# A change to a kernel

A Trainium2 kernel in raw Bass. Each change is traced through the code before it is run; then its result is given, and at the end why.

## The inputs

From the reference program:

~~~python
D_MODEL = 1024
BATCH = 1
SEQ = 512
DEPTH = 2
DEC_BATCH = 8
DEC_SEQ = 8
PAST_LEN = 2048
PAGE_SIZE = 128
N_MIXERS = 2
N_MLSTM = (DEPTH + 1) // 2
N_SWA = DEPTH // 2
MLSTM_HEADS = 4
MLSTM_DV = D_MODEL // MLSTM_HEADS
MLSTM_DK = MLSTM_DV // 2
MLSTM_CHUNK = 64
SWA_HEAD_DIM = 64
SWA_HEADS = D_MODEL // SWA_HEAD_DIM
SWA_KV_HEADS = 4
SWA_GROUP = SWA_HEADS // SWA_KV_HEADS
WINDOW = 128
ROT_DIM = SWA_HEAD_DIM // 4
ROPE_THETA = 500000.0
D_FF = 2816
CONV_W = 3
EPS = 1e-6
kernel_name = 'hybrid_mlstm_swa_convglu_step'
_drawn_inputs = setup_inputs
def setup_inputs(seed: int = 0) -> dict:
    key = jax.random.key(seed)
    ks = jax.random.split(key, 24)
    f32 = jnp.float32
    nrm = lambda k, shape, s: jax.random.normal(k, shape, f32) * s
    w_buf = min(WINDOW, PAST_LEN)
    mlstm_in_width = 2 * MLSTM_HEADS * MLSTM_DK + 2 * MLSTM_HEADS * MLSTM_DV + 2 * MLSTM_HEADS
    swa_in_width = (SWA_HEADS + 2 * SWA_KV_HEADS) * SWA_HEAD_DIM
    b_gates = jnp.concatenate([
        nrm(ks[0], (N_MLSTM, MLSTM_HEADS), 0.1),
        3.0 + nrm(ks[1], (N_MLSTM, MLSTM_HEADS), 0.1)], axis=-1)
    return {
        'x_prompt': nrm(ks[2], (BATCH, SEQ, D_MODEL), 1.0),
        'x_sample': nrm(ks[3], (DEC_BATCH, DEC_SEQ, D_MODEL), 1.0),
        'state_mlstm_C': nrm(ks[4], (N_MLSTM, DEC_BATCH, MLSTM_HEADS, MLSTM_DK, MLSTM_DV), 0.1),
        'state_mlstm_n': nrm(ks[5], (N_MLSTM, DEC_BATCH, MLSTM_HEADS, MLSTM_DK), 0.5),
        'state_mlstm_m': nrm(ks[6], (N_MLSTM, DEC_BATCH, MLSTM_HEADS), 1.0),
        'cache_swa_k': nrm(ks[7], (N_SWA, DEC_BATCH, w_buf, SWA_KV_HEADS, SWA_HEAD_DIM), 1.0),
        'cache_swa_v': nrm(ks[8], (N_SWA, DEC_BATCH, w_buf, SWA_KV_HEADS, SWA_HEAD_DIM), 1.0),
        'state_ffn_conv': nrm(ks[9], (DEPTH, DEC_BATCH, CONV_W - 1, D_FF), 1.0),
        'norm_mix': 1.0 + nrm(ks[10], (DEPTH, D_MODEL), 0.02),
        'norm_ffn': 1.0 + nrm(ks[11], (DEPTH, D_MODEL), 0.02),
        'w_mlstm_in': nrm(ks[12], (N_MLSTM, D_MODEL, mlstm_in_width), D_MODEL ** -0.5),
        'b_mlstm_gates': b_gates,
        'mlstm_head_norm': 1.0 + nrm(ks[13], (N_MLSTM, MLSTM_HEADS * MLSTM_DV), 0.02),
        'w_mlstm_out': nrm(ks[14], (N_MLSTM, MLSTM_HEADS * MLSTM_DV, D_MODEL), (MLSTM_HEADS * MLSTM_DV) ** -0.5),
        'w_swa_qkv': nrm(ks[15], (N_SWA, D_MODEL, swa_in_width), D_MODEL ** -0.5),
        'swa_q_norm': 1.0 + nrm(ks[16], (N_SWA, SWA_HEAD_DIM), 0.02),
        'swa_k_norm': 1.0 + nrm(ks[17], (N_SWA, SWA_HEAD_DIM), 0.02),
        'swa_sinks': nrm(ks[18], (N_SWA, SWA_HEADS), 0.5),
        'w_swa_out': nrm(ks[19], (N_SWA, SWA_HEADS * SWA_HEAD_DIM, D_MODEL), (SWA_HEADS * SWA_HEAD_DIM) ** -0.5),
        'w_ffn_up': nrm(ks[20], (DEPTH, D_MODEL, 2 * D_FF), D_MODEL ** -0.5),
        'ffn_conv_w': nrm(ks[21], (DEPTH, CONV_W, D_FF), CONV_W ** -0.5),
        'ffn_conv_b': nrm(ks[22], (DEPTH, D_FF), 0.02),
        'w_ffn_down': nrm(ks[23], (DEPTH, D_FF, D_MODEL), D_FF ** -0.5),
    }
def setup_inputs(seed=0):
    import zlib
    import numpy as np
    out = dict(_drawn_inputs(seed))
    spreads = {}
    factors = {'mlstm_head_norm': 4.544,
     'swa_q_norm': 8.0,
     'swa_k_norm': 2.834,
     'swa_sinks': 64.0,
     'ffn_conv_b': 4.068}
    for name, (base, spread) in spreads.items():
        noise = np.random.default_rng([zlib.crc32(name.encode()), seed]).standard_normal(out[name].shape)
        drawn = base * np.exp(spread * noise) if base else spread * noise
        out[name] = __import__('jax').numpy.asarray(drawn.astype(out[name].dtype))
    for name, factor in factors.items():
        out[name] = (out[name] * factor).astype(out[name].dtype)
    return out
~~~

## The kernel

This version passes the check below. Parts that the changes do not touch are left out, as marked.

~~~python
import concourse.bass as bass
from concourse import mybir
from contextlib import ExitStack
D = 1024
SEQ = 512
NB, TB = 8, 8
NS = NB * TB
T = SEQ + NS
HALF = T // 2
KD = D // 128
FF = 2816
KF = FF // 128
TT = 5
ROWS = [128, 128, 128, 128, NS]
MH, DK, DV = 4, 128, 256
# ... lines 16 to 58 left out
CONST = [("ident", 128), ("ones", 128), ("eps", 1), ("sel", 4 * 128), ("cmask", 128), ("bmask", NS), ("blk", NB),
# ... lines 60 to 70 left out
NFIRST = COFF["sel"][0]
def build(nc, I, O):
# ... lines 73 to 75 left out
    with ctx:
# ... lines 77 to 101 left out
        three = sb("three", [128, TT * DV + T])
        sqsum, rstd = three[:, 0:T], three[:, TT * DV:]
# ... lines 104 to 119 left out
        vM = sb("vM", [128, TT, MH, DV + 1], into=ph)
        so = sb("so", [128, 4, T], into=ph)
        C0 = sb("C0", [128, 2, NB, DV], into=ph)
# ... lines 123 to 126 left out
        sel16 = sb("sel16", [68, 4 * 128], bf16, into=ph)
# ... lines 128 to 148 left out
        Cst = sb("Cst", [128, 2, 4, DV + 1], into=ph)
        w4 = sb("w4", [128, 2, SEQ], into=ph)
        ws64 = sb("ws64", [NS, MH, NS], into=ph)
        wsP = sb("wsP", [NS, MH, 128], into=ph)
        qr = sb("qr", [128, 2, SEQ - 128], into=ph)
# ... lines 154 to 162 left out
        ftok = three[:, 0:TT * DV].rearrange("p (a b) -> p a b", a=TT)
        stat = sb("stat", [128, 4, TT], into=ph)
# ... lines 165 to 170 left out
        both = ExitStack()
# ... lines 172 to 219 left out
        val1 = C[:, COFF["sel"][0]:COFF["sel"][0] + T]
# ... lines 221 to 228 left out
        PS = ctx.enter_context(nc.psum_tensor("PS", [128, 8, 512], f32))
# ... lines 230 to 256 left out
        hsem = {s: sem("head_" + s) for s in ("r", "d", "s", "ss", "es", "ws", "nraw", "nq", "q", "e", "w", "kwm", "u", "c", "num", "cs", "csi",
# ... lines 258 to 282 left out
        def split_act(act, n, freed=None, inc=1):
            num, slot, turn = n
# ... lines 285 to 287 left out
            elif not (isinstance(num, int) and num < RING):
                act.wait_ge(unit_used, num - (RING - 1))
            nc.scalar.activation(wH[:, slot, :], stage[:, slot, :], ACT.Copy, scale=WSCALE).then_inc(hi_ready, inc)
        def split_dve(dve, n, inc=1):
            num, slot, turn = n
            dve.wait_ge(hi_ready, num + inc)
# ... lines 294 to 323 left out
        def down_bank(g, bank=None):
            p, j = divmod(g, BLOCKS)
            return PS[:, 4 * (p % 2) + (BANK[j] if bank is None else bank), 0:HALF]
        def block_high(act, L, g):
# ... lines 328 to 342 left out
            nc.scalar.activation(blk[:, g % RING, 0, :], WEIGHT[j], ACT.Copy, scale=WSCALE).then_inc(hi_ready, 1)
        def block_low(dve, L, g):
            num = block_num(L, g)
            dve.wait_ge(hi_ready, num + 1)
# ... lines 347 to 368 left out
        def n2_high(act, L, i):
# ... lines 370 to 373 left out
            nc.scalar.activation(sH[:, 0:WQ], stage[:, 1, 0:WQ], ACT.Copy, scale=WSCALE).then_inc(hi_ready, 1)
# ... lines 375 to 378 left out
        def s34_high(act, L, i):
# ... lines 380 to 383 left out
            nc.scalar.activation(sH[:, WQ:3 * WQ], stage[:, 1, :], ACT.Copy, scale=WSCALE).then_inc(hi_ready, 2)
# ... lines 385 to 433 left out
        def keep_block(act, L, g):
# ... lines 435 to 444 left out
            nc.scalar.activation(val[row][:, a:a + HALF], down_bank(g), ACT.Copy).then_inc(ff["copied"], 1)
# ... lines 446 to 484 left out
        def fm_unit(pe, n, ks, xs, out, first, last, k_wait=None, done=True, at=0):
            num, slot, _ = n
            pe.wait_ge(lo_ready, num + 1)
# ... lines 488 to 529 left out
        def act_tile(act, name, i, row, m, buf):
            act.wait_ge(res[name][0], m + 1 + SX[name])
            nc.scalar.activation(zH[:, m, :], xT[:, m, :], ACT.Copy, scale=pd[:, m, row:row + 1]).then_inc(nrm["hi"], 1)
            act.wait_ge(res[name][1], m + 1)
            nc.scalar.activation(ntmp[:, buf, :], xT[:, m, :], ACT.Square).then_inc(nrm["tmp"], 1)
# ... lines 535 to 541 left out
        def pair_scaled(act, L, k):
# ... lines 543 to 546 left out
            for q in range(2):
                m = nc.scalar.activation(zz[:, 2 * q:2 * q + 2, :], halves(xT[:, k + KQ * q, :]), ACT.Copy,
# ... lines 549 to 561 left out
        def t_high(act, L, k):
            act.wait_ge(turned_x["sum"], 4 * L + k + 1)
            nc.scalar.activation(newTH[:, :, k, :], tt4[:, :, :], ACT.Copy).then_inc(turned_x["high"], 1)
# ... lines 565 to 730 left out
        def act_stripe(act, r, a=0, b=4, n=0):
            m, _ = done_order(r)
            act.wait_ge(ytr, r + 1 + n)
            nc.scalar.activation(ytok[:, a:b, 128 * m:128 * (m + 1)],
                                 PS[:, stripe_banks(r, n)[0], 128 * a:128 * b].rearrange("p (a t) -> p a t", t=128),
                                 ACT.Copy).then_inc(yA, 1)
# ... lines 737 to 741 left out
        def act_ffn(act, L):
# ... lines 743 to 756 left out
            def hidden_raw(i):
                act.wait_ge(ff["h32"], KF * L + 2 * i + 2)
                nc.scalar.activation(hidH[:, i, 0:3, :], h4[:, 1:4, :], ACT.Copy).then_inc(mix["raw"], 1)
            def hidden_turned(i):
                act.wait_ge(mix["sum"], KH * L + i + 1)
                nc.scalar.activation(hidH[:, i, 3:7, :], tmix, ACT.Copy).then_inc(mix["high"], 1)
            def keep(i, which):
# ... lines 764 to 767 left out
                nc.scalar.activation(val[row][:, a:a + HALF], up_psum(0), ACT.Copy).then_inc(ff["copied"], 1)
# ... lines 769 to 829 left out
            def norm_tile(r):
                m, adds = done_order(r)
                act.wait_ge(added, adds)
                nc.scalar.activation(zH[:, m, :], xT[:, m, :], ACT.Copy, scale=pd[:, m, 1:2]).then_inc(nrm["hi"], 1)
                act.wait_ge(down_sq, r + 1)
                nc.scalar.activation(ntmp[:, r % 2, :], xT[:, m, :], ACT.Square).then_inc(nrm["tmp"], 1)
            for g in range(PAIRS * BLOCKS):
                p, j = divmod(g, BLOCKS)
                keep_block(act, L, g)
                if L and g == 0:
                    act.wait_ge(ctr, 1)
                    for lay in range(2):
                        nc.scalar.activation(crow[:, lay, :], PS[0:CONV_ROWS, 4 + lay, :], ACT.Copy).then_inc(cin, 1)
# ... lines 843 to 1121 left out
        def group_evac(act, g):
# ... lines 1123 to 1125 left out
            if kind == "cache":
                J, b = divmod(4 * args, NB)
                m = nc.scalar.activation(KcT[:, J, b:b + 4, :], ps, ACT.Copy)
            elif kind == "q":
                c, tt = args
                if tt < 4:
                    m = nc.scalar.activation(qTT[:, c, :, 128 * tt:128 * (tt + 1)], ps, ACT.Copy, scale=qwT[:, 0:1])
                else:
                    m = nc.scalar.activation(qS[:, c, :, :].rearrange("p b (g t) -> p g b t", t=TB),
                                             ps[:, :, 0:NS].rearrange("p g (b t) -> p g b t", t=TB), ACT.Copy,
                                             scale=qwT[:, 0:1])
            else:
                m = nc.scalar.activation(kTT[:, :, 128 * args:128 * args + ROWS[args]], ps[:, 0:2, 0:ROWS[args]],
                                         ACT.Copy)
            m.then_inc(asem["trA"], 1)
        def st_of(x):
            return x % 4 if ITEMS[x][0] >= 0 else 4 + ITEMS[x][1]
        LATE_SPLIT = NI - 1
        DEFERRED = 0
        def late(x):
            return ITEMS[x][0] < 0 or x < DEFERRED
        def lates(x):
            return sum(late(y) for y in range(x))
        def last_late(x):
            return max((y for y in range(x) if late(y)), default=None)
        def qkv_part(c, tt, part):
            src, cols = tm_parts(tt)[part]
            c0 = 512 * QKV[c]
            if c == 0:
                return src, qtok[0:ROWS[tt], tt, c0 + cols.start:c0 + cols.stop], cols
            dst = qtok[0:ROWS[tt], tt, c0:c0 + 512].rearrange("p (g a d) -> p a g d", a=2, d=HD)
            if tt < TT - 1:
                return src.rearrange("p (a g d) -> p a g d", a=2, d=HD), dst, cols
            return src.rearrange("p (g d) -> p g d", d=HD), dst[:, part], cols
        def score_banks(x):
            return 2 * (x % 2)
        def out_of(x):
            n, J, hp = ITEMS[x]
            if n >= 0:
                return (PS[:, 7 if late(x) else 6, 0:256].rearrange("p (a q) -> p a q", a=2),
                        (lambda h: h[:, 4 * J + hp:4 * J + hp + 3:2, 128 * n:128 * (n + 1)]))
            return (PS[:, 7, 0:256].rearrange("p (i k t) -> p i k t", i=4, t=TB),
# ... lines 1168 to 1173 stand in the diff
        def x_tile(a, tt):
            return a[:, :, 128 * tt:128 * tt + ROWS[tt]]
        def x_turned(tt):
            return PS[:, 2 * (tt % 4):2 * (tt % 4) + 2, :].rearrange("p a (k t) -> p (a k) t", t=128)[:, :, 0:ROWS[tt]]
        @block.tensor
        def _(pe):
            pe.wait_ge(dI, 16)
            pe.wait_ge(dD, 16 * 3)
            for k in range(KD):
                m = nc.tensor.transpose(PS[:, 6, 5 * k:5 * (k + 1)], rowsD[:, 128 * k:128 * (k + 1)], ident[0:5, 0:5])
            m.then_inc(pd_tr, 1)
            def keep_busy(tt, bank, n):
                for k in range(n):
                    nc.tensor.transpose(PS[:, bank, 128 * (k % 4):128 * (k % 4 + 1)],
                                        xtok[:, tt, 128 * k:128 * (k + 1)], ident)
            for tt in range(TT):
                if tt == 2:
                    keep_busy(0, 4, 5)
                if tt == 3:
                    pe.wait_ge(pd_in, 1)
                    keep_busy(0, 6, 8)
                if tt == 4:
                    pe.wait_ge(xA, 1)
                    keep_busy(0, 0, 6)
                pe.wait_ge(dX[tt], 16)
                r = ROWS[tt]
                for k in range(KD):
                    m = nc.tensor.transpose(PS[:, 2 * (tt % 4) + k // 4, 128 * (k % 4):128 * (k % 4) + r],
                                            xtok[0:r, tt, 128 * k:128 * (k + 1)], ident[0:r, 0:r])
                m.then_inc(x_tr, 1)
            def first_unit():
                pe.wait_ge(xA, 2)
                pe.wait_ge(lo_ready, 1)
                for hf in range(2):
# ... lines 1208 to 1281 left out
            for c in range(2):
                if c:
                    gate_columns()
                for u in range(4):
                    if c:
                        keys_turn(u)
                    num, slot, _ = unit("v", c, u)
                    pe.wait_ge(lo_ready, num + 1)
# ... lines 1290 to 1292 left out
                        rows = ROWS[tt]
                        for kk in range(2):
                            for a, b in THREE:
                                m = tm_product(tt, (hnH, hnL)[b][:, 2 * u + kk, 128 * tt:128 * tt + rows],
                                               (wH, wL)[a][:, slot, 512 * kk:512 * (kk + 1)],
                                               u == 0 and kk == 0 and (a, b) == THREE[0],
                                               u == 3 and kk == 1 and (a, b) == THREE[2])
                        if tt == TT - 1:
                            m.then_inc(unit_used, 1)
                        elif u == 3:
                            m.then_inc(tile_done["v"], 1)
            keys_turn(4)
            def gate_tile(t):
                if t == 0:
                    pe.wait_ge(gsem["kw"], 4)
                elif t % 2:
                    pe.wait_ge(free["o"], t)
                else:
                    pe.wait_ge(hsem["csi"], t)
                fm_unit(pe, unit("o", t // 4, t % 4), range(KD), normed, pair(3), True, True)
            def sample_weights():
                pe.wait_ge(free["v"], TT + 10)
                pe.wait_ge(gsem["kts"], 1)
                for h in range(MH):
                    nc.tensor.matmul(PS[0:NS, 3, NS * h:NS * (h + 1)], sel16[:, 128 * h:128 * h + NS],
                                     R16[:, SEQ:T], start=(h == 0), stop=False, skip_group_check=True)
                for h in range(MH):
                    nc.tensor.matmul(PS[0:NS, 3, NS * h:NS * (h + 1)], ident16[0:NS, 0:NS], bm16[:, :],
                                     start=False, stop=(h == MH - 1), skip_group_check=True)
                for h in range(MH):
                    m = nc.tensor.matmul(PS[0:NS, 3, 256 + NS * h:256 + NS * (h + 1)], kT[:, h, SEQ:T],
                                         qT[:, h, SEQ:T], start=False, stop=True, skip_group_check=True)
                m.then_inc(hsem["ss"], 1)
                for h in range(MH):
# ... lines 1327 to 1344 stand in the diff
                                 stop=True).then_inc(hsem["d"], 1)
                for i in range(4):
                    m = nc.tensor.matmul(PS[:, 2, 128 * i:128 * (i + 1)], kT[:, h, 128 * i:128 * (i + 1)],
                                         qT[:, h, 128 * i:128 * (i + 1)], start=True, stop=True)
                m.then_inc(hsem["s"], 1)
            def head_states(h, chunks):
                for i in chunks:
                    if i >= 2:
                        pe.wait_ge(hsem["c"], 4 * h + i - 1)
                    elif h:
                        pe.wait_ge(hsem["f"], h)
                    else:
                        pe.wait_ge(hsem["nraw"], 2)
                    nc.tensor.matmul(PS[:, 4 + i % 2, 0:DV + 1], kw[:, i, 128 * h:128 * (h + 1)], vM[:, i, h, :],
                                     start=True, stop=True).then_inc(hsem["u"], 1)
            def head_old_memories(h):
                hb = h % 2
                pe.wait_ge(hsem["q"], h + 1)
                if h == 0:
                    pe.wait_ge(hsem["ws"], 1)
                pe.wait_ge(dC0[hb], 16 * (h // 2 + 1))
                nc.tensor.matmul(PS[:, 3, 0:DV + 1], wsP[:, h, :], vM[0:NS, 4, h, :], start=True, stop=False,
                                 skip_group_check=True)
                nc.tensor.matmul(PS[:, 3, DV:DV + 1], nqP[:, hb, :], ones[:, 0:1], start=False, stop=False,
                                 skip_group_check=True)
                for s in range(2):
                    for g in range(4):
                        nc.tensor.matmul(PS[32 * g:32 * (g + 1), 3, 0:DV], qsP[:, hb, s, 32 * g:32 * (g + 1)],
                                         C0[:, hb, 4 * s + g, :], start=False, stop=(s == 1), skip_group_check=True)
            def head_values(h):
# ... lines 1375 to 1380 stand in the diff
                    nc.tensor.matmul(out, w, vM[:, i, h, 0:DV], start=True, stop=(i == 0), skip_group_check=True)
                    if i:
                        q = qr[:, hb, 128 * (i - 1):128 * i]
                        nc.tensor.matmul(out, q, Cst[:, hb, i - 1, 0:DV], start=False, stop=True,
                                         skip_group_check=True)
                    m = nc.tensor.matmul(nq, w, ones[:, 0:1], start=True, stop=(i == 0), skip_group_check=True)
                    if i:
                        m = nc.tensor.matmul(nq, q, Cst[:, hb, i - 1, DV:DV + 1], start=False, stop=True,
                                             skip_group_check=True)
                m.then_inc(hsem["num"], 1)
            def head_samples(h, rnd):
                if rnd == 0:
                    pe.wait_ge(free["o"], 2 * h + 2)
                    pe.wait_ge(hsem["kwm"], h + 1)
                else:
                    pe.wait_ge(hsem["csi"], 2 * h + 1)
                for i in range(2):
                    for g in range(2):
                        b = 4 * g + 2 * rnd + i
                        m = nc.tensor.matmul(PS[:, 6 + g, 256 * i:256 * (i + 1)], kwm[32 * g:32 * (g + 1), b, :],
                                             vM[32 * g:32 * (g + 1), 4, h, 0:DV], start=True, stop=True)
                m.then_inc(hsem["cs"], 1)
# ... lines 1403 to 1409 stand in the diff
                    for tt in range(4):
                        nc.tensor.transpose(PS[:, long[e], 128 * tt:128 * (tt + 1)],
# ... lines 1412 to 1428 stand in the diff
                head_samples(h, 0)
                head_values(h)
                head_samples(h, 1)
            def mout_part(u, ks, k_wait=None):
                fm_unit(pe, unit("mout", 0, u), ks, gated, pair(MOUT_PAIR[u]), ks[0] == 0, ks[-1] == KD - 1,
                        k_wait=k_wait, done=(ks[-1] == KD - 1), at=ks[0])
            def gated_ready(k):
                pe.wait_ge(hsem["lo"], k + 1)
            pe.wait_ge(res["mout"][0], 2)
            mout_part(0, range(6), gated_ready)
            pe.wait_ge(hsem["csi"], 2 * MH)
            mout_part(1, range(4))
            pe.wait_ge(hsem["f"], MH)
            nc.tensor.transpose(PS[0:36, 3, 2 * DK:3 * DK], nnew[:, :], ident)
            head_turn(MH - 1)
            def mout_half(hf, ks):
                num, slot, _ = unit("mout", 0, 2)
                pe.wait_ge(lo_ready, num + 1)
                for k in ks:
                    for a, b in THREE:
                        m = nc.tensor.matmul(pair(MOUT_PAIR[2])[:, hf, :], (wH, wL)[a][:, slot, 128 * k:128 * (k + 1)],
                                             gated(b, k)[:, HALF * hf:HALF * (hf + 1)],
                                             start=(k == 0 and (a, b) == THREE[0]),
                                             stop=(k == KD - 1 and (a, b) == THREE[2]))
                return m
            mout_part(1, range(4, 6))
            mout_half(0, range(6))
            mout_part(0, range(6, KD), gated_ready)
            mout_part(1, range(6, KD))
            pe.wait_ge(res["mout"][0], 4)
            mout_half(0, range(6, KD))
            pe.wait_ge(hsem["g"], 2 * MH)
            pe.wait_ge(hsem["nin"], 1)
            mout_half(1, range(KD)).then_inc(unit_used, 1)
# ... lines 1463 to 1505 left out
            for c in range(3):
                for u in range(4):
# ... lines 1508 to 1510 left out
                    num, slot, _ = unit("qkv", c, u)
                    pe.wait_ge(lo_ready, num + 1)
# ... lines 1513 to 1690 left out
        def _(act):
# ... lines 1692 to 1695 left out
            def x_high(tt):
                act.wait_ge(nrm["tmp"], tt + 1)
                nc.scalar.activation(x_tile(hnH, tt), x_tile(z32, tt), ACT.Copy).then_inc(nrm["hi"], 1)
            def x_copy(tt):
                nc.scalar.activation(x_tile(xT, tt), x_turned(tt), ACT.Copy).then_inc(xA, 1)
# ... lines 1701 to 1711 left out
            for tt in range(TT):
                x = xtok[0:ROWS[tt], tt, :]
                m = nc.scalar.activation(x, x, ACT.Square, accum_out=xss[0:ROWS[tt], tt:tt + 1])
# ... lines 1715 to 1719 left out
            nc.scalar.activation(gwH[:, :, :], gwS[:, :, :], ACT.Copy, scale=WSCALE).then_inc(gsem["w_hi"], 1)
# ... lines 1721 to 1723 left out
            nc.scalar.activation(halves(rstd[:, :]), pair(3), ACT.Copy).then_inc(nrm["rs"], 1)
# ... lines 1725 to 1736 left out
            nc.scalar.activation(R[:, T:T + RW], R[:, T:T + RW], ACT.Exp).then_inc(gsem["exps"], 1)
            nc.scalar.activation(E1[:, 0:SEQ], GB[:, 0:SEQ], ACT.Exp, scale=-2.0)
            nc.scalar.activation(E1[:, SEQ:].rearrange("p (g s t) -> p s g t", s=4, t=TB)[:, 0:2],
                                 GB[:, SEQ:T].rearrange("p (s g t) -> p s g t", s=2, t=TB), ACT.Exp, scale=-2.0)
            nc.scalar.activation(WS[:, :], WS[:, :], ACT.Exp).then_inc(gsem["rows"], 1)
            for u in range(4):
                split_act(act, ahead(unit("v", 0, u)))
            act.wait_ge(gsem["cols"], 1)
            for j in range(4):
                act.wait_ge(gsem["kt"], j + 1)
                for h in range(MH):
                    m = nc.scalar.activation(kw[:, j, 128 * h:128 * (h + 1)], PS[:, 6 + j % 2, 128 * h:128 * (h + 1)],
                                             ACT.Copy, scale=gcol[:, j, 4 + h:5 + h])
                m.then_inc(gsem["kw"], 1)
                split_act(act, ahead(unit("v", 1, j)))
            act.wait_ge(gsem["kt"], TT)
            nc.scalar.activation(kts[:, :], PS[0:NS, 6, :], ACT.Copy).then_inc(gsem["kts"], 1)
            def gate_sigmoid(t):
                act.wait_ge(hsem["sat"], t + 1)
                o = so[:, t % 4, :]
                link("A", act, nc.scalar.activation(o, o, ACT.Exp))
                link("A", act, nc.scalar.activation(o, o, ACT.Ln, bias=ones[:, 0:1]))
                nc.scalar.activation(o, o, ACT.Exp, scale=-1.0).then_inc(hsem["so"], 1)
                split_act(act, ahead(unit("o", t // 4, t % 4)))
            def head_exps(h):
                hb = h % 2
                act.wait_ge(hsem["d"], h + 1)
                if h >= 2:
                    act.wait_ge(hsem["num"], h - 1)
                for i in range(4):
                    m = nc.scalar.activation(w4[:, hb, 128 * i:128 * (i + 1)], PS[:, 0, 128 * i:128 * (i + 1)],
                                             ACT.Exp, bias=gcol[:, i, h:h + 1])
                m.then_inc(hsem["e"], 1)
            def head_high(h):
# ... lines 1771 to 1782 stand in the diff
                                                 bias=gcol[0:NS, 4, g:g + 1])
                    m.then_inc(hsem["es"], 1)
# ... lines 1785 to 1790 stand in the diff
                    act.wait_ge(hsem["z"], h)
# ... lines 1792 to 1805 stand in the diff
            nc.scalar.activation(nrow[:, :], PS[0:36, 3, 2 * DK:3 * DK], ACT.Copy).then_inc(hsem["nin"], 1)
            act_fm_res(act, "mout", 1, 2, 0)
            act_rstd(act, 1)
            t_high(act, 0, KQ - 1)
            act_ffn(act, 0)
            def column_rstd():
                act.wait_ge(nrm["ps"], 3)
                tall, short = rcol[:, 0:4], rcol[0:NS, 4:5]
                nc.scalar.activation(tall, PS[:, 5, 0:4], ACT.Ln, bias=eps, scale=1.0 / D)
                link("A", act, nc.scalar.activation(short, PS[0:NS, 5, 4:5], ACT.Ln, bias=eps[0:NS, :], scale=1.0 / D))
                nc.scalar.activation(tall, tall, ACT.Exp, scale=-0.5)
                link("A", act, nc.scalar.activation(short, short, ACT.Exp, scale=-0.5))
                nc.scalar.activation(tall, tall, ACT.Copy, scale=1.0 / WSCALE)
                nc.scalar.activation(short, short, ACT.Copy, scale=1.0 / WSCALE).then_inc(nrm["rs"], 1)
                act.wait_ge(nrm["rs"], 3)
            act.preload_act_table_set("natural_log_exp_and_others")
            def rms(c):
                act.wait_ge(asem["rss"], c + 1)
                r = rss[:, :, 0:8 if c else 4]
                link("A", act, nc.scalar.activation(r, r, ACT.Ln, bias=eps, scale=1.0 / HD))
                m = nc.scalar.activation(r, r, ACT.Exp, scale=-0.5)
                if c == 2:
                    link("A", act, m)
                    r = rss[:, 0:TT - 1, :]
                    m = nc.scalar.activation(r, r, ACT.Copy, scale=HD ** -0.5)
                m.then_inc(asem["rs"], 1)
            act.wait_ge(asem["cz"], 2)
            for c in range(3):
                for u in range(3):
                    if c == 2:
                        for g in BEFORE_UNIT[u]:
                            group_evac(act, g)
                    if c and u == 0:
                        rms(c - 1)
                    split_act(act, ahead(unit("qkv", c, u)))
# ... lines 1841 to 1848 left out
                for tt in range(TT):
                    tm_done(act, "qkv", c, tt)
                    r = ROWS[tt]
                    for part in range(len(tm_parts(tt))):
                        src, dst, cols = qkv_part(c, tt, part)
                        wide = min(normed_cols, cols.stop) - cols.start
                        if wide > 0:
                            m = nc.scalar.activation(sqx(tt)[0:r, cols.start:cols.start + wide], tm_parts(tt)[part][0][:, 0:wide],
                                                     ACT.Square, scale=rcol[0:r, tt:tt + 1])
                        if c < 2:
                            m = nc.scalar.activation(dst, src, ACT.Copy, scale=rcol[0:r, tt:tt + 1])
# ... lines 1860 to 1880 left out
            def out_high(x):
# ... lines 1882 to 1886 left out
                nc.scalar.activation(cols(hnH), src, ACT.Copy).then_inc(asem["oh"], 1)
# ... lines 1888 to 1893 left out
            for x in range(NI):
# ... lines 1895 to 1906 left out
                if n == 0:
                    nc.scalar.activation(PT[:, x % 2, 1, :], PS[:, 5, :], ACT.Copy).then_inc(asem["pt"], 1)
                else:
                    nc.scalar.activation(PT[:, x % 2, :, :], PS[:, 4:6, :], ACT.Copy).then_inc(asem["pt"], 1)
# ... lines 1911 to 1920 left out
        def _(dve):
# ... lines 1922 to 2016 left out
            nc.vector.memset(vM[:, :, :, DV:DV + 1], 1.0)
            nc.vector.memset(R16[:, :], 0.0)
            link("V", dve, nc.vector.memset(sel16[:, :], 0.0))
            dve.wait_ge(dC, 16)
            for part in range(3):
                nc.vector.tensor_copy(sel16[32 * part:32 * part + 4, :], const("sel", 4))
# ... lines 2023 to 2030 left out
            for c in range(2):
# ... lines 2032 to 2049 left out
                for tt in range(TT):
                    tm_done(dve, "v", c, tt)
                    dst = vM[0:ROWS[tt], tt, 2 * c:2 * c + 2, 0:DV]
# ... lines 2053 to 2065 left out
            def head_queries(h):
                hb = h % 2
                n0h = n0T[:, :].rearrange("p (s g h) -> p s g h", s=2, h=MH)[:, :, :, h:h + 1]
                dve.wait_ge(hsem["r"], h + 1)
                if h >= 2:
                    dve.wait_ge(hsem["num"], h - 1)
                own = qsP[:, hb, :, :].rearrange("p s (g r t) -> p s g r t", r=4, t=TB)
# ... lines 2073 to 2076 left out
                nc.vector.tensor_copy(dec[:, hb, 0:3],
                                      PS[:, 1, 0:SEQ - 128].rearrange("p (i t) -> p i t", t=128)[:, :, 127])
                nc.vector.tensor_copy(dec[:, hb, 3:3 + NB], samples(PS[:, 1, RW - NS:RW])[:, :, TB - 1])
                for s in range(2):
                    nc.vector.tensor_tensor(spread(nqP[:, hb, :])[:, s], own[:, s, :, s, :],
                                            n0h[:, s].to_broadcast([128, 4, TB]), ALU.mult)
                nc.vector.tensor_tensor(qr[:, hb, :], qT[:, h, 128:SEQ], PS[:, 1, 0:SEQ - 128],
                                        ALU.mult).then_inc(hsem["q"], 1)
            def head_weights(h):
                hb = h % 2
                dve.wait_ge(hsem["e"], h + 1)
                dve.wait_ge(hsem["s"], h + 1)
                nc.vector.tensor_tensor(w4[:, hb, :], w4[:, hb, :], PS[:, 2, :], ALU.mult).then_inc(hsem["w"], 1)
# ... lines 2090 to 2092 left out
            def sample_weights():
                dve.wait_ge(hsem["es"], 1)
                for h in range(MH):
                    m = nc.vector.tensor_tensor(spread(wsP[:, h, :]), by_group(ws64[:, h, :]),
                                                by_group(PS[0:NS, 3, 256 + NS * h:256 + NS * (h + 1)]), ALU.mult)
                m.then_inc(hsem["ws"], 1)
            def head_keys(h):
                if h:
                    dve.wait_ge(hsem["cs"], 2 * h)
                nc.vector.tensor_tensor(kwm[:, :, :], kts[:, 128 * h:128 * (h + 1)].unsqueeze(1).to_broadcast([NS, NB, DK]),
                                        wsm[:, h, :].unsqueeze(2).to_broadcast([NS, NB, DK]), ALU.mult) \
                    .then_inc(hsem["kwm"], 1)
            def head_states(h, chunks):
                hb = h % 2
                dve.wait_ge(hsem["q"], h + 1)
                if h >= 2:
                    dve.wait_ge(c_out[hb], 32 * (h // 2))
                for i in chunks:
                    dve.wait_ge(hsem["u"], 4 * h + i + 1)
                    if i == 0:
                        nc.vector.tensor_copy(Cst[:, hb, 0, :], PS[:, 4, 0:DV + 1]).then_inc(hsem["c"], 1)
                        continue
                    dve.wait_ge(hsem["c"], 4 * h + i)
                    nc.vector.scalar_tensor_tensor(out=Cst[:, hb, i, :], in0=Cst[:, hb, i - 1, :],
                                                   scalar=dec[:, hb, i - 1:i], in1=PS[:, 4 + i % 2, 0:DV + 1],
                                                   op0=ALU.mult, op1=ALU.add).then_inc(hsem["c"], 1)
            def gate_input(t):
                dve.wait_ge(unit_used, SEG0["o"] + t + 1)
                o = so[:, t % 4, :]
                nc.vector.scalar_tensor_tensor(out=halves(o), in0=pair(3), scalar=-1.0 / WSCALE,
                                               in1=halves(rstd[:, :]), op0=ALU.mult, op1=ALU.mult).then_inc(free["o"], 1)
                dve.wait_ge(free["o"], t + 1)
                nc.vector.tensor_scalar(o, o, 88.0, None, ALU.min).then_inc(hsem["sat"], 1)
            def head_normaliser(h):
# ... lines 2127 to 2133 stand in the diff
                link("V", dve, nc.vector.scalar_tensor_tensor(out=stat[:, 1, :], in0=e1c[:, :, h], scalar=EPS,
                                                              in1=stat[:, 1, :], op0=ALU.mult, op1=ALU.max))
            def head_stats(h):
                dve.wait_ge(hsem["sq"], h + 1)
                nc.vector.scalar_tensor_tensor(out=stat[:, 2, :], in0=stat[:, 0, :], scalar=1.0 / DV,
                                               in1=stat[:, 1, :], op0=ALU.mult, op1=ALU.add).then_inc(hsem["z"], 1)
            def head_new_memories(h, rnd):
                hb = h % 2
                dve.wait_ge(hsem["cs"], 2 * h + rnd + 1)
                if rnd == 0:
                    n0h = n0T[:, :].rearrange("p (b h) -> p b h", h=MH)[:, :, h]
                    nc.vector.tensor_copy(nnew[:, h:h + 1], Cst[:, hb, 3, DV:DV + 1])
                    link("V", dve, nc.vector.tensor_tensor(nmul[:, :], n0h, dec[:, hb, 3:3 + NB], ALU.mult))
                    nc.vector.tensor_tensor(nnew[:, 4:36].rearrange("p (b h) -> p b h", h=MH)[:, :, h], nmul[:, :],
                                            nraw[:, NB * h:NB * (h + 1)], ALU.add)
                for i in range(2):
                    for g in range(2):
                        b = 4 * g + 2 * rnd + i
                        m = nc.vector.scalar_tensor_tensor(
                            out=C0[:, hb, b, :], in0=C0[:, hb, b, :], scalar=dec[:, hb, 3 + b:4 + b],
                            in1=PS[:, 6 + g, 256 * i:256 * (i + 1)], op0=ALU.mult, op1=ALU.add)
                m.then_inc(hsem["csi"], 1)
            def head_gate(h):
                dve.wait_ge(hsem["t"], h + 1)
                dve.wait_ge(hsem["so"], 2 * h + 2)
                if h:
                    dve.wait_ge(hsem["lo"], 2 * h)
                long, short = turn_banks(h)
                for e in range(2):
                    nw, o = pd[:, 2 * h + e, 4:5], so[:, (2 * h + e) % 4, :]
                    nc.vector.scalar_tensor_tensor(out=hs[:, e, 0:SEQ], in0=PS[:, long[e], :], scalar=nw, in1=o[:, 0:SEQ],
                                                   op0=ALU.mult, op1=ALU.mult)
                    for s in range(2):
                        m = nc.vector.scalar_tensor_tensor(
                            out=by_group(hs[:, e, SEQ:T])[:, s], in0=spread(PS[:, short, 128 * e:128 * (e + 1)])[:, s],
                            scalar=nw, in1=by_group(o[:, SEQ:T])[:, s], op0=ALU.mult, op1=ALU.mult)
                    m.then_inc(hsem["g"], 1)
            def head_low(h):
                for e in range(2):
                    dve.wait_ge(hsem["hi"], 2 * h + e + 1)
                    nc.vector.tensor_tensor(gated(1, 2 * h + e), hs[:, e, :], gated(0, 2 * h + e),
                                            ALU.subtract).then_inc(hsem["lo"], 1)
            dve.wait_ge(gsem["kts"], 1)
            dve.wait_ge(hsem["pad"], 1)
            for h in range(MH):
# ... lines 2179 to 2186 stand in the diff
                head_states(h, range(4) if h else (0, 1))
                if h:
                    head_gate(h - 1)
                split_dve(dve, ahead(unit("o", h // 2, 2 * (h % 2))))
# ... lines 2191 to 2196 stand in the diff
                head_new_memories(h, 0)
                split_dve(dve, ahead(unit("o", h // 2, 2 * (h % 2) + 1)))
                head_normaliser(h)
                head_new_memories(h, 1)
                head_stats(h)
            head_gate(MH - 1)
            head_low(MH - 1)
            dve.wait_ge(hsem["lo"], 2 * MH)
            dve_fm_res(dve, "mout", 1, 2, 0, MOUT_PAIR)
            dve_ffn(dve, 0)
            def norm_rope(c):
                nh = 8 if c else 4
                c0 = 512 * QKV[c]
                x = qtok[:, :, c0:c0 + 64 * nh]
                x4 = x.rearrange("p t (h d) -> p t h d", d=HD)
                nc_ = nc.vector
                dve.wait_ge(free["qkv"], TT * (c + 2))
                out = rss[:, :, 0:nh]
                if c:
                    out = out.rearrange("p t (g a) -> p t a g", a=2)
                for tt in range(TT):
                    s = sqx(tt)[0:ROWS[tt], 0:64 * nh]
                    if c:
                        s = s.rearrange("p (a g d) -> p a g d", a=2, d=HD)
                    else:
                        s = s.rearrange("p (h d) -> p h d", d=HD)
                    m = nc_.tensor_reduce(out[0:ROWS[tt], tt], s, AX.X, ALU.add)
                m.then_inc(asem["rss"], 1)
                yield
                dve.wait_ge(asem["rs"], c + 1)
                link("V", dve, nc_.tensor_tensor(x4, x4, rss[:, :, 0:nh].unsqueeze(3).to_broadcast([128, TT, nh, HD]),
                                                 ALU.mult))
                yield
                if c == 0:
# ... lines 2231 to 2367 left out
        def _(sp):
            def load(n, src, cols=1024):
                num, slot, _turn = n
                if not (isinstance(num, int) and num < RING):
                    sp.wait_ge(lo_ready, num - (RING - 1))
# ... lines 2373 to 2440 left out
            fm("o", win, 2 * MH * DK + MH * DV)
# ... lines 2442 to 2466 left out
        def _(pool):
# ... lines 2468 to 2479 left out
            g0 = 2 * MH * DK + 2 * MH * DV
# ... lines 2481 to 2499 left out
            for h in range(MH):
                pool.wait_ge(hsem["csi"], 2 * h + 2)
                store(O["sample_C"][0, :, h].rearrange("b d e -> d b e"), C0[:, h % 2, :, :], c_out[h % 2])
                store(O["prompt_C"][0, 0, h], Cst[:, h % 2, 3, 0:DV], c_out[h % 2])
# ... lines 2504 to 2552 left out
def constants():
# ... lines 2554 to 2561 left out
    put("sel", np.kron(np.eye(4), np.ones((1, 128))), 4)
# ... lines 2563 to 2568 left out
    for tt in range(4):
# ... lines 2570 to 2594 left out
_OUTS = [("y_prompt", (1, SEQ, D)), ("y_sample", (NB, TB, D)),
         ("prompt_C", (1, 1, MH, DK, DV)), ("prompt_n", (1, 1, MH, DK)), ("prompt_m", (1, 1, MH)),
         ("prompt_k", (1, 1, WIN, KVH, HD)), ("prompt_v", (1, 1, WIN, KVH, HD)), ("prompt_conv", (2, 1, 2, FF)),
         ("sample_C", (1, NB, MH, DK, DV)), ("sample_n", (1, NB, MH, DK)), ("sample_m", (1, NB, MH)),
# ... lines 2599 to 2607 left out
    I = {n: nc.dram_tensor("in_" + n, a.shape, f32, kind="ExternalInput").ap() for n, a in arrays.items()}
# ... lines 2609 to 2612 left out
~~~

## The check

Each version is built for the chip and then run in the instruction-level simulator with its race detector on. The run must end, and the outputs must be finite and agree with the reference within bounds. A version can fail by a data race, a semaphore race, a deadlock, NaN or inf, wrong values, a read of memory that it has not written, or a refusal by the build. The simulator fills memory that was never written with NaN and refuses most reads of bytes that still belong to an earlier tile. The race detector takes semaphore waits and drains, with what follows from them, as order. Queue order serves between TensorE's matmuls and transposes, except in the row-tile case below; on another engine it does not order a compute instruction's write after an earlier compute instruction's read, whatever the distance. It also counts as data races, when nothing orders them, two engines on one PSUM bank and 32-partition quadrant, reads included; two matmuls from different row tiles of one tiling mode into one bank and quadrant; and two Pool instructions in which different Q7 cores both read or both write the same 16 partitions, the cores being counted from each operand's start partition. A wait on an engine's compute instruction covers its earlier compute instructions. Most reads of SBUF or PSUM bytes last written under another tensor's name are refused, padding included.

## Change 1, to the kernel above

~~~diff
--- before.py
+++ after.py
@@ -1168,6 +1168,7 @@
                     (lambda h: h[:, :, SEQ + 32 * J:SEQ + 32 * (J + 1)].rearrange("p k (i t) -> p i k t", t=TB)))
         def turn_banks(h):
             return ((0, 2), 1) if h < MH - 1 else ((4, 5), 3)
+        NUM_BANK = (0, 2, 4, 5)
         MOUT_PAIR = (0, 3, 1, 2)
         QK_PAIR = (1, 0, 2, 1, 0, 2, 1, 3)
         diag = ntmp[:, :, :].rearrange("p a b -> p (a b)")
@@ -1327,18 +1328,21 @@
                     m = nc.tensor.matmul(PS[:, 4, NB * h:NB * (h + 1)], kts[:, 128 * h:128 * (h + 1)], wsm[:, h, :],
                                          start=(h == 0), stop=True, skip_group_check=True)
                 m.then_inc(hsem["nraw"], 1)
-            def head_scores(h):
+            def head_rows(h):
                 if h == 0:
                     pe.wait_ge(free["v"], TT + 8)
                     pe.wait_ge(gsem["parts"], 1)
                     pe.wait_ge(hsem["pad"], 1)
                 else:
-                    pe.wait_ge(hsem["w"], h)
                     pe.wait_ge(hsem["q"], h)
                 if h >= 2:
                     pe.wait_ge(hsem["g"], 2 * (h - 1))
                 sel = sel16[:, 128 * h:128 * (h + 1)]
                 nc.tensor.matmul(PS[:, 1, 0:RW], sel, R16[:, T:T + RW], start=True, stop=True).then_inc(hsem["r"], 1)
+            def head_scores(h):
+                if h:
+                    pe.wait_ge(hsem["g"], 2 * h)
+                sel = sel16[:, 128 * h:128 * (h + 1)]
                 nc.tensor.matmul(PS[:, 0, :], sel, R16[:, 0:SEQ], start=True, stop=False)
                 nc.tensor.matmul(PS[:, 0, :].rearrange("p (i t) -> p i t", i=4), ident16[:, :],
                                  cm16[:, :].unsqueeze(1).to_broadcast([128, 4, 128]), start=False,
@@ -1375,6 +1379,16 @@
                 hb = h % 2
                 pe.wait_ge(hsem["w"], h + 1)
                 pe.wait_ge(hsem["c"], 4 * h + 4)
+                if h < MH - 1:
+                    for i in range(4):
+                        out = PS[:, NUM_BANK[i], 0:DV + 1]
+                        m = nc.tensor.matmul(out, w4[:, hb, 128 * i:128 * (i + 1)], vM[:, i, h, :], start=True,
+                                             stop=(i == 0))
+                        if i:
+                            m = nc.tensor.matmul(out, qr[:, hb, 128 * (i - 1):128 * i], Cst[:, hb, i - 1, :],
+                                                 start=False, stop=True)
+                    m.then_inc(hsem["num"], 1)
+                    return
                 for i in range(4):
                     out, nq = PS[:, 4 + i // 2, DV * (i % 2):DV * (i % 2 + 1)], PS[:, 3, DV + 1 + i:DV + 2 + i]
                     w = w4[:, hb, 128 * i:128 * (i + 1)]
@@ -1403,7 +1417,6 @@
             def head_turn(h):
                 pe.wait_ge(hsem["f"], h + 1)
                 if h + 1 < MH:
-                    pe.wait_ge(hsem["w"], h + 2)
                     pe.wait_ge(hsem["q"], h + 2)
                 long, short = turn_banks(h)
                 for e in range(2):
@@ -1412,17 +1425,20 @@
                                             ftok[:, tt, 128 * e:128 * (e + 1)], ident)
                     m = nc.tensor.transpose(PS[:, short, 128 * e:128 * (e + 1)], ftok[:, 4, 128 * e:128 * (e + 1)], ident)
                 m.then_inc(hsem["t"], 1)
+            head_rows(0)
             head_scores(0)
             sample_weights()
             for h in range(MH):
                 if h:
-                    head_scores(h)
+                    head_rows(h)
                 gate_tile(2 * h)
                 head_states(h, (0, 1))
                 if h:
                     head_turn(h - 1)
                     head_states(h, (2, 3))
                 gate_tile(2 * h + 1)
+                if h:
+                    head_scores(h)
                 head_old_memories(h)
                 if h == 0:
                     head_states(h, (2, 3))
@@ -1771,12 +1787,16 @@
                 for e in range(2):
                     act.wait_ge(hsem["g"], 2 * h + e + 1)
                     nc.scalar.activation(gated(0, 2 * h + e), hs[:, e, :], ACT.Copy).then_inc(hsem["hi"], 1)
-            def num_of(tt):
-                return PS[:, 3, 0:DV] if tt == 4 else PS[:, 4 + tt // 2, DV * (tt % 2):DV * (tt % 2 + 1)]
+            def num_of(h, tt):
+                if tt == 4:
+                    return PS[:, 3, 0:DV]
+                if h < MH - 1:
+                    return PS[:, NUM_BANK[tt], 0:DV]
+                return PS[:, 4 + tt // 2, DV * (tt % 2):DV * (tt % 2 + 1)]
             act.wait_ge(gsem["m_out"], 32)
             for h in range(MH):
-                head_exps(h)
                 if h == 0:
+                    head_exps(h)
                     act.wait_ge(hsem["ss"], 1)
                     for g in range(MH):
                         m = nc.scalar.activation(ws64[:, g, :], PS[0:NS, 3, NS * g:NS * (g + 1)], ACT.Exp,
@@ -1785,6 +1805,7 @@
                 gate_sigmoid(2 * h)
                 if h:
                     head_high(h - 1)
+                    head_exps(h)
                 gate_sigmoid(2 * h + 1)
                 act.wait_ge(hsem["num"], h + 1)
                 if h:
@@ -1792,14 +1813,14 @@
                 for tt in range(TT):
                     if tt == TT - 1:
                         act.wait_ge(hsem["nq"], h + 1)
-                    m = nc.scalar.activation(ftok[:, tt, :], num_of(tt), ACT.Square,
+                    m = nc.scalar.activation(ftok[:, tt, :], num_of(h, tt), ACT.Square,
                                              accum_out=stat[:, 0, (tt + 1) % TT:(tt + 1) % TT + 1])
                 m.then_inc(hsem["sq"], 1)
                 act.wait_ge(hsem["z"], h + 1)
                 link("A", act, nc.scalar.activation(stat[:, 2, :], stat[:, 2, :], ACT.Ln))
                 link("A", act, nc.scalar.activation(stat[:, 3, :], stat[:, 2, :], ACT.Exp, scale=-0.5))
                 for tt in range(TT):
-                    m = nc.scalar.activation(ftok[:, tt, :], num_of(tt), ACT.Copy,
+                    m = nc.scalar.activation(ftok[:, tt, :], num_of(h, tt), ACT.Copy,
                                              scale=stat[:, 3, (tt + 1) % TT:(tt + 1) % TT + 1])
                 m.then_inc(hsem["f"], 1)
             head_high(MH - 1)
@@ -2127,7 +2148,11 @@
                 dve.wait_ge(hsem["num"], h + 1)
                 if h:
                     dve.wait_ge(hsem["f"], h)
-                nc.vector.tensor_copy(stat[:, 1, :], PS[:, 3, DV:DV + TT]).then_inc(hsem["nq"], 1)
+                if h < MH - 1:
+                    nc.vector.tensor_copy(stat[:, 1, 1:4], PS[:, 0:5:2, DV])
+                    nc.vector.tensor_copy(stat[:, 1, 0:5:4], PS[:, 3:6:2, DV]).then_inc(hsem["nq"], 1)
+                else:
+                    nc.vector.tensor_copy(stat[:, 1, :], PS[:, 3, DV:DV + TT]).then_inc(hsem["nq"], 1)
                 dve.wait_ge(hsem["nq"], h + 1)
                 link("V", dve, nc.vector.scalar_tensor_tensor(out=stat[:, 1, :], in0=stat[:, 1, :], scalar=EPS,
                                                               in1=stat[:, 1, :], op0=ALU.mult, op1=ALU.mult))
@@ -2179,8 +2204,7 @@
                 head_queries(h)
                 if h == 0:
                     sample_vectors()
-                head_weights(h)
-                if h == 0:
+                    head_weights(h)
                     sample_weights()
                 head_keys(h)
                 gate_input(2 * h)
@@ -2191,6 +2215,8 @@
                 if h:
                     head_low(h - 1)
                 gate_input(2 * h + 1)
+                if h:
+                    head_weights(h)
                 if h == 0:
                     head_states(h, (2, 3))
                     dve.wait_ge(hsem["c"], 4)
~~~

### Trace

1. The diff, in order.
- `NUM_BANK = (0, 2, 4, 5)` is added.
- PE: `head_scores` splits. `head_rows` writes bank 1 and increments `r`; `head_scores` writes banks 0 and 2, with a new wait `g >= 2*h`. The waits on `w >= h` go.
- PE `head_values`: for h = 0..2, four groups of 257 columns go to banks 0, 2, 4, 5.
- PE `head_turn`: the wait `w >= h+2` goes.
- PE loop: `head_rows` stands first, and `head_scores` comes after `gate_tile(2*h+1)`.
- ACT: `num_of(h, tt)` uses the new banks; `head_exps(h)` moves after `head_high(h-1)` for h > 0.
- DVE `head_normaliser`: two strided PSUM reads replace one read of bank 3. `head_weights(h)` moves after `gate_input(2h+1)` for h > 0.

2. Bank 1. `head_rows(1)` waits `q >= 1`, so `head_queries(0)` has finished reading the rows. `head_turn(0)` writes bank 1 after `q >= 2`. `head_rows(2)` waits `q >= 2` and `g >= 2`, so `head_gate(0)` has read the short transposes. For h = 3 it waits `g >= 4`. Closed by `pe.wait_ge(hsem["g"], 2 * (h - 1))`.

3. Banks 0 and 2 without the `w` waits. `head_turn(0)` overwrites them after `f >= 1`. ACT increments `f` after its copies of all numerators, and these followed `num >= 1`, which followed `w >= 1`, itself behind `e` and `s`. So the exp and weight reads are over. `head_scores(1)` then overwrites the transposes after `g >= 2`, meaning both halves of `head_gate(0)`. `head_values(1)` overwrites the scores after `w >= 2`; `w` is incremented by the DVE multiply that reads bank 2, after `e >= 2` from the ACT reads of bank 0. These orders hold.

4. Banks 4 and 5. `head_values(h)` waits `c >= 4h+4`, so all four state reads by DVE are complete. The next `head_states(h+1, (0, 1))` waits `f >= h+1`, when ACT has copied the numerators. DVE's column reads also precede `f`, because ACT waits `nq` before its last Square. The write side closes here.

5. Does the new order deadlock at h = 1? PE: rows(1), gate tile 2, states 0 and 1, turn(0) needing `q >= 2`, states 2 and 3, gate tile 3, then scores(1) needing `g >= 2`. DVE: queries(1), keys, `gate_input(2)`, all states, `head_gate(0)` needing `t >= 1` and `so >= 2`, a split, `head_low(0)`, `gate_input(3)`, then `head_weights(1)`. ACT: `gate_sigmoid(2)`, `head_high(0)` on `g`, `head_exps(1)` on `d >= 2`, `gate_sigmoid(3)`. PE's scores depend only on DVE's `head_gate(0)`, which precedes any need for `e >= 2`. ACT's `d >= 2` then comes, `sat >= 4` comes from `gate_input(3)`, and no cycle is found. The later heads repeat this with both counts raised; the last head takes the old banks for its values.

6. Arithmetic of the new groups. With `start=True` the first matmul clears its bank; each of the four groups has its own bank, so none clears another's bits. For i = 0 it stops at once; for i = 1..3 the `Cst` product of 257 columns is added. The ones column `vM[:, :, :, DV:DV + 1]` is memset to 1.0, so column 256 holds the row sum, equal to the former product with `ones`. 257 fp32 values take 1028 bytes, within one 2 KiB bank.

7. The column mapping. `PS[:, 0:5:2, DV]` gives banks 0, 2, 4, that is tiles 0, 1, 2, into stat columns 1, 2, 3. `PS[:, 3:6:2, DV]` gives banks 3 and 5, that is the samples and tile 3, into columns 0 and 4. ACT's index `(tt + 1) % TT` puts tile 4 in 0 and tile 3 in 4. It matches. Each copy has one PSUM input and an SBUF output, legal for the Vector engine.

8. Who else reads those banks while DVE reads them? DVE at h = 0: `dve.wait_ge(hsem["num"], h + 1)`, then a read of banks 0, 2, 4 at column 256, then of 3 and 5, and only the latter increments `nq`. ACT at h = 0: `act.wait_ge(hsem["num"], h + 1)`, then Square on `num_of(0, 0)`, which is bank 0, then 2, 4, 5. Its wait on `nq` stands under `if tt == TT - 1`, before tile 4 alone. Both engines are released by the same `num >= 1`.

9. Could another wait order them? DVE reaches its copies after `head_new_memories(0, 0)` and a `split_dve`, whose waits are `cs` and `hi_ready`. The printed ACT split for that unit sits in `gate_sigmoid(1)`, before the Squares, so it says nothing of their end. ACT's `z` wait at h > 0 names the previous head. `sq` is awaited by DVE only in `head_stats`, after these copies. So no edge joins the Square on bank 0 with the copy on bank 0, in either direction. The columns differ, 0..255 against 256, but the Trainium skill's page on PSUM states that two engines on one bank and quadrant collide whichever columns they touch, reads against reads included. All 128 partitions are used by both.

10. The replaced code had no such pair: DVE read only bank 3, and ACT touched bank 3 only after `nq`, while its earlier Squares were on banks 4 and 5. The same late `nq` wait no longer covers four of the five banks. For the last head the old arrangement stays, so the fault belongs to h = 0, 1, 2.

11. Weighing. The sums, columns, write-after-read orders and progress all come out sound on the printed lines. The unordered ACT Square and DVE column copy on banks 0, 2, 4 (and 5) is a bank conflict present from the first head, independent of schedule because no wait exists. The forecast is that the race detector reports it.

Verdict before the run: it fails with a data race (chance of passing: 4 in 100).

### Result

The version failed with a data race.

~~~text
PsumBankConflict: PSUM bank conflict (core 0): Activation READ(PS) and the earlier DVE READ(PS) both use PSUM bank 0, partitions 0-31, and nothing orders them: the earlier instruction is DVE instruction #135 and engine Activation is only synchronized with DVE instructions through #126.
Prior Instruction I-9276 : DVE TensorCopy wait:S[head_num]>=1 out=[dt.float32@stat_set+6:[[20, 128], [1, 3]]] in=[dt.float32@PS_set+256:[[4096, 128], [1024, 3]]] 
Current Instruction I-7518 : ACT Activation wait:S[head_num]>=1 out=[dt.float32@three_set:[[1856, 128], [1, 256]], dt.float32@stat_set+1:[[20, 128], [1, 1]]] in=[dt.float32@PS_set:[[4096, 128], [1, 256]], 0, 1, 0] func=ActivationFunctionType.Square 
~~~

## Trying a fix

Step 8 found this fault. Activation I-7518 is the Square on `num_of(0, 0)`, DVE I-9276 the copy of `PS[:, 0:5:2, DV]`; both wait only `head_num` at 1, and both read bank 0. DVE instruction #135 lies beyond the synchronized #126, so the `nq` wait must precede the first Square.

~~~diff
--- before.py
+++ after.py
@@ -1812,5 +1812,5 @@
                     act.wait_ge(hsem["z"], h)
                 for tt in range(TT):
-                    if tt == TT - 1:
+                    if tt == (0 if h < MH - 1 else TT - 1):
                         act.wait_ge(hsem["nq"], h + 1)
                     m = nc.scalar.activation(ftok[:, tt, :], num_of(h, tt), ACT.Square,
~~~

For h = 0..2 every Square now follows `nq`, and DVE's increment on its second copy covers the first, so banks 0, 2, 3, 4 and 5 are ordered. No cycle appears: before `nq` DVE needs `cs`, the earlier split, `num` and the previous head's `f`, none of which needs this head's Squares. The last head keeps its sound order. The remaining risk is a second fault behind the first, in the moved scores or a left-out line. Chance of passing: 88 in 100.

The patched version passed the check.

The run confirms the order in the simulator; it was not run on a chip. The patch cures the fault at heads 0 to 2 and keeps the whole change. It gives up the overlap of the first four Squares with DVE's copies there. "the `nq` wait must precede the first Square" is too strong: DVE could instead copy after `sq`, with ACT's `nq` wait removed.

## Why change 1 failed

The check's text and the Trainium skill's page on PSUM decide the case: two engines on one bank and quadrant conflict, reads and disjoint columns included. Before the change, DVE's read stayed in bank 3, where the late `nq` wait ordered it before ACT's Square. A chip is exposed too: the page measured ScalarE and VectorE reads that overlapped raising `PSUM_COLLISION`, mostly with wrong data. Whether these two would overlap there is not run.

The trace in hindsight. The forecast was right, by the true cause. Steps 8 and 9 decided it.

One side remark is false. Step 10 says "ACT touched bank 3 only after `nq`"; at head 0 the `ws64` Exps read `PS[0:NS, 3, ...]` earlier, ordered before DVE's reads through `es`. The finding does not rest on it.

The patched version keeps the split, the moved exps and weights, the 257-column groups and the two strided copies. Its pass supports steps 2 to 5 on progress and overwriting, step 6 on the sums and step 7 on the column mapping, in the simulator and within the check's bounds. No run tested any of these parts alone.

To carry over. When a change brings the accesses of two engines, reads included, into one PSUM bank and 32-partition quadrant, check that waits, or what follows from them, order the two on every such bank, not only on the bank where the old wait stood.
